# A change to a kernel

A Trainium2 kernel in raw Bass. Each change is traced through the code before it is run; then its result is given, and at the end why.

## The inputs

From the reference program:

~~~python
D_MODEL = 1024
BATCH = 1
SEQ = 512
DEPTH = 2
GRID_W = 64
CTX_LEN = 256
HEAD_DIM = 64
GROUP_W = D_MODEL // 4
N_HEADS = GROUP_W // HEAD_DIM
N_KV_HEADS = N_HEADS // 2
GQ = N_HEADS // N_KV_HEADS
KV_W = N_KV_HEADS * HEAD_DIM
IN_W = 5 * GROUP_W + 2 * (GROUP_W + 2 * KV_W)
SHORT_CONV = 3
CONF_CONV = 31
WINDOW = 128
Q_BLOCK = 128
N_EXPERTS = 16
EXPERT_FF = D_MODEL
CAPACITY_FACTOR = 2
ROPE_THETA = 10000.0
EPS = 1e-6
DEPTH_2 = 1
ROPE_THETA_2 = 500000.0
D_FF = 2816
MLA_HEADS = 8
MLA_Q_RANK = 256
MLA_KV_RANK = 128
MLA_NOPE = 64
MLA_ROPE = 32
MLA_V = 64
MLA_WIDTH = MLA_HEADS * MLA_V
DIFF_HEADS = 4
DIFF_HEAD_DIM = 64
DIFF_ROT = DIFF_HEAD_DIM // 4
DIFF_WIDTH = DIFF_HEADS * 2 * DIFF_HEAD_DIM
IN_SPLITS = (MLA_Q_RANK, MLA_KV_RANK, MLA_ROPE, DIFF_WIDTH, DIFF_WIDTH, DIFF_WIDTH, D_MODEL, D_MODEL)
IN_COLS = sum(IN_SPLITS)
_first_inputs = second_inputs
_narrow_inputs = second_inputs
_drawn_inputs = setup_inputs
def setup_inputs(seed=0):
    out = dict(first_inputs(seed))
    for name, value in second_inputs(seed + 1).items():
        if name != "x":
            out[name + "_2"] = value
    return out
def setup_inputs(seed=0):
    import zlib
    import numpy as np
    out = dict(_drawn_inputs(seed))
    spreads = {}
    factors = {'sink': 8.0,
     'q_norm_g': 8.0,
     'k_norm_g': 8.0,
     'diff_lam_q2_2': 7.208,
     'diff_lam_k2_2': 7.208}
    for name, (base, spread) in spreads.items():
        noise = np.random.default_rng([zlib.crc32(name.encode()), seed]).standard_normal(out[name].shape)
        drawn = base * np.exp(spread * noise) if base else spread * noise
        out[name] = __import__('jax').numpy.asarray(drawn.astype(out[name].dtype))
    for name, factor in factors.items():
        out[name] = (out[name] * factor).astype(out[name].dtype)
    return out
~~~

## The kernel

This version passes the check below. Parts that the changes do not touch are left out, as marked.

~~~python
from contextlib import ExitStack
import numpy as np
import concourse.bass as bass
from concourse import mybir
F32 = mybir.dt.float32
U32 = mybir.dt.uint32
I32 = mybir.dt.int32
F32R = mybir.dt.float32r
BF16 = mybir.dt.bfloat16
ALU = mybir.AluOpType
ACT = mybir.ActivationFunctionType
AX = mybir.AxisListType
P = 128
D = 1024
KD = D // P
SEQ = 512
CTX = 256
ST = SEQ // P
CT = CTX // P
NTOK = SEQ + CTX
LAYERS = 2
HD = 64
HEADS = 4
EPS = 1e-6
GRID_W = 64
EXPERTS = 16
CAP_X = 2 * SEQ // EXPERTS
CAP_C = 2 * CTX // EXPERTS
TAPS_A = 3
TAPS_B = 31
# ... lines 31 to 35 left out
MASKED = -1.0e30
D_FF = 2816
F_CHUNKS = D_FF // P
# ... lines 39 to 43 left out
D_HEADS, D_ROT = 4, 16
# ... lines 45 to 50 left out
class Stage:
    def __init__(self, name, layer=0, bank_uses=(), signals=None, units=(), repeat_units=0, **facts):
        self.name, self.layer, self.facts = name, layer, facts
        self.signals = dict(signals or {})
        for b, n in enumerate(bank_uses):
            if n:
                self.signals[f"bank{b}"] = n
        self.units = list(units)
        self.repeat_units = repeat_units
        self.base = {}
        self.number = 0
    def at(self, signal, n):
        return self.base.get(signal, 0) + n
def place_stages(stages):
    total = {}
    unit = 0
    for number, stage in enumerate(stages):
        stage.number = number
        stage.base = dict(total)
        stage.first_unit = unit
        unit += len(stage.units) + stage.repeat_units
        for name, n in stage.signals.items():
            total[name] = total.get(name, 0) + n
    return total
def heads_of(layer):
    tiles = ST + CT if layer == 0 else ST
    return [(qt, kind, h) for qt in range(tiles) for kind in range(2) for h in range(HEADS)]
def key_tiles(qt, kind):
    context = list(range(ST, ST + CT))
# ... lines 80 to 84 left out
class Steps:
    def __init__(self, eng, sem):
        self.eng, self.sem, self.n, self.turns = eng, sem, 0, 0
# ... lines 88 to 98 left out
    def end_loop(self, turns):
        assert self.n - self.start == self.per_turn, (self.n - self.start, self.per_turn)
        self.n, self.turns = self.start + self.per_turn * turns, 0
def block_one_stages(a):
    stages = []
    def weight_unit(source, cols):
        lo, hi = cols
        def load(slot):
            out = slot.rearrange("p (k n) -> p k n", k=KD)[:, :, 0:hi - lo]
            return out, source[:, lo:hi].rearrange("(k p) n -> p k n", p=P)
        return load
    for l in range(LAYERS):
# ... lines 111 to 116 stand in the diff
            units=[(weight_unit(a["ada_w"][l], (512 * n, 512 * n + 512)), (n % BANKS, n // BANKS))
                   for n in range(n_ada)]))
        for first, last, row in ((0, ST, 0), (ST, ST + CT, 1)):
            stages.append(norm_stage("norm", l, range(first, last), row=row, scale=1, shift=0, store=False))
        n_chunks = CONV_COLS // P
# ... lines 122 to 125 left out
        for lo, hi in spans:
            g = (hi // P) * parts - 1
            units.append((weight_unit(a["w_in"][l], (lo, hi)), (g % BANKS, g // BANKS)))
        stages.append(Stage("conv_in", l, bank_uses=[(groups - b + BANKS - 1) // BANKS for b in range(BANKS)],
                            units=units, parts=parts))
        last_pair = ((all_tiles - 1) % 3 * 2, (all_tiles - 1) // 3)
        stages.append(Stage(
            "qkv", l, bank_uses=[2, 0, 2, 0, 2, 0, all_tiles, all_tiles],
            signals=dict(head_sums=all_tiles, head_roots=all_tiles, qk_ready=all_tiles),
# ... lines 135 to 141 left out
        stages.append(Stage(
            "attend", l, bank_uses=[n_units // 2, 0, n_units // 2, 0, n_units, sum(wide), groups, groups],
            signals=dict(neg_max=n_units, sink_exp=sinks),
            wide=wide))
        stages.append(Stage("conv_out", l, bank_uses=[2], signals=dict(centered=1, squared=2, normed=2)))
# ... lines 147 to 150 left out
        stages.append(Stage(
            "w_out", l, bank_uses=uses, signals=dict(rows_loaded=32),
            units=[(weight_unit(a["w_out"][l], (512 * j, 512 * j + 512)), last_pair) for j in range(2)], tiles=tiles))
        stages.append(norm_stage("norm", l, range(0, ST), row=0, scale=4, shift=3, store=True))
        if l == 0:
            stages.append(norm_stage("norm", l, range(ST, ST + CT), row=1, scale=4, shift=3, store=True))
        stages.append(Stage("route", l, bank_uses=[1, 1, 1 if l == 0 else 0, 1],
                            signals=dict(logit_exp=1, affinity=1, ranked=1), tiles=tiles))
        uses = [EXPERTS + 1, EXPERTS + 1, EXPERTS, 2 * EXPERTS, EXPERTS, 2 * EXPERTS, EXPERTS, EXPERTS]
        stages.append(Stage("experts", l, bank_uses=uses, repeat_units=6 * EXPERTS,
                            signals=dict(gathered0=8 * EXPERTS + 16, gathered1=8 * EXPERTS + 16, scattered=16 * EXPERTS, y_free=EXPERTS + 2,
                                         x_high=2 * (EXPERTS + 1), w_high=12 * EXPERTS, w_split=12 * EXPERTS, half_read=6 * EXPERTS,
                                         act_high=2 * EXPERTS), tiles=tiles))
        stages.append(Stage("combine", l, signals=dict(rows_loaded=32, moe_rows0=16 * (tiles // 2), moe_rows1=16 * (tiles // 2), added=tiles), tiles=tiles))
    return stages
def block_two_stages(a):
# ... lines 167 to 173 left out
    def gain_norm(gain, turned=True, split=False):
        st = norm_stage("norm" if turned else "norm_rows", 0, range(ST), row=0, scale=0, shift=None, store=False)
        st.facts["gain"] = gain
        st.facts["split"] = split
        if split:
            st.signals["h_high"] = 2 * ST
        if not turned:
            st.signals = dict(rows_loaded=16, mean_root=ST)
        return st
    def ffn(which):
        units = []
        for u in range((F_CHUNKS + 3) // 4):
            last = min(F_CHUNKS, 4 * u + 4) - 1
            for n, name in enumerate(("gate", "up")):
                units.append((unit(a[f"ffn{which}_w_{name}_2"], (0, D), (512 * u, 128 * (last + 1))),
                              (2 * (last % 4) + n, last // 4)))
        up = Stage("ffn_up", which, bank_uses=[len(range(b // 2, F_CHUNKS, 4)) for b in range(BANKS)],
                   signals=dict(w_high=2 * F_CHUNKS, w_split=2 * F_CHUNKS), units=units)
        units = []
        for k0 in range(0, F_CHUNKS, 4):
            k1 = min(F_CHUNKS, k0 + 4)
            reader = (BANKS - 1, 0) if k1 == F_CHUNKS else ("down_read", k1 - 1)
            units.append((unit(a[f"ffn{which}_w_down_2"], (k0 * P, k1 * P), (0, D)), reader))
        down = Stage("ffn_down", which, bank_uses=[1] * BANKS, units=units,
                     signals=dict(down_read=F_CHUNKS - 1, w_high=F_CHUNKS, w_split=F_CHUNKS))
# ... lines 199 to 201 left out
    for half in range(2):
        c = 4 * half + 3
        cols = (512 * half, 512 * half + 512)
        merge_units.append((unit(a["w_proj_2"], (0, D), cols), (4 * (c % 2) + 3, c // 2)))
        for n, start in enumerate((GATES, GATES + D)):
            merge_units.append((unit(w_in, (0, D), (start + cols[0], start + cols[1])), (4 * (c % 2) + 2 * n, c // 2)))
    groups = 4 * L_HEADS // 2 + 4 * D_HEADS
    n_units = 2 * groups
# ... lines 210 to 216 stand in the diff
              units=[(unit(w_in, (0, D), (0, LATENT)), ((ST - 1) % 2, (ST - 1) // 2))]),
        Stage("latent_qk", bank_uses=[ST, 0, ST, 0, ST, ST, ST, ST], signals=dict(q_rows=ST, k_rows=ST),
              units=[(unit(a["mla_w_uq_2"], (0, Q_RANK), (0, L_HEADS * L_QK)), (0, ST - 1)),
                     (unit(a["mla_w_ukv_2"], (0, KV_RANK), (0, L_HEADS * (NOPE + L_V))), (2, ST - 1))]),
        Stage("diff_in", bank_uses=[ST, 0, ST, 0, ST, ST], signals=dict(qk_rows=ST),
              units=[(unit(w_in, (0, D), (LATENT + D_W * j, LATENT + D_W * j + D_W)), (0 if j < 2 else 2, ST - 1))
                     for j in range(3)]),
        Stage("attend_two", bank_uses=[n_units // 2] * 4 + [groups // 2] * 4,
              signals=dict(neg_max=n_units, y_sum=4 * D_HEADS, y_root=4 * D_HEADS, y_rows=groups)),
        Stage("merge", bank_uses=[KD // 2] * BANKS, signals=dict(merged=KD), units=merge_units),
        Stage("project", bank_uses=[1, 0, 1, 0, 1, 0, 1, 0],
# ... lines 228 to 230 left out
        Stage("store", signals=dict(stored=16)),
# ... lines 232 to 236 left out
def norm_stage(name, layer, tiles, row, scale, shift, store):
# ... lines 238 to 242 left out
    signals = dict(rows_loaded=32 if shift is not None else 16, mean_root=len(tiles), h_ready=len(tiles))
    if store:
        for q in range(2):
            signals[f"h_stored{q}"] = 16 * len(tiles[q::2])
    return Stage(name, layer, bank_uses=uses, signals=signals, tiles=tiles, row=row, scale=scale, shift=shift, store=store)
def two_blocks_kernel(nc, a, out, stages):
    with ExitStack() as ctx:
        def sb(name, shape, dtype=F32):
            return ctx.enter_context(nc.sbuf_tensor(name, shape, dtype))
        class Semaphores(dict):
            def __missing__(self, name):
                self[name] = ctx.enter_context(nc.semaphore(name))
                return self[name]
        sem = Semaphores()
        mods_rows = [nc.dram_tensor(f"mods_rows{l}", [2, 6 * D], F32).ap() for l in range(LAYERS)]
        h_rows = [nc.dram_tensor(f"h_rows{l}", [NTOK, D], F32).ap() for l in range(LAYERS)]
        moe_rows = [nc.dram_tensor(f"moe_rows{l}", [NTOK, D], F32).ap() for l in range(LAYERS)]
        bank = ctx.enter_context(nc.psum_tensor("bank", [P, BANKS, BANK], F32))
# ... lines 261 to 263 left out
        X = sb("X", [P, ST + CT, D])
        HT_at = (nc.sbuf_base + 31) // 32 * 32
        HT = sb("HT", [P, KD, NTOK])
        ident = sb("ident", [P, P])
        band = sb("band", [P, 2, P])
        mean_of = sb("mean_of", [P, P])
        rope_cos = sb("rope_cos", [P, ST, HD])
        rope_sin = sb("rope_sin", [P, ST, HD])
        head_gain = sb("head_gain", [P, LAYERS, 6, HD])
        conv_a_w = sb("conv_a_w", [P, LAYERS, 2, TAPS_A])
        conv_b_w = sb("conv_b_w", [P, LAYERS, 2, TAPS_B])
        conv_vec = sb("conv_vec", [P, 3, LAYERS, 2])
        sink = sb("sink", [P, LAYERS, HEADS])
        router = sb("router", [P, LAYERS, KD, EXPERTS])
        silu_c = sb("silu_c", [P, KD, 2])
        eps = sb("eps", [P, 1])
# ... lines 280 to 284 left out
        def rounded(name, base, first, *shape):
            return nc.alloc_sbuf_tensor_at(name, [P, *shape], F32R, offset=base + 4 * first)
        low_slots = rounded("low_slots", slots_at, 0, SLOTS, KD, 512)
        at = [0]
        def carve_rounded(name, *shape):
            first = at[0]
            at[0] += int(np.prod(shape))
            assert at[0] <= arena.shape[1], at[0]
            return rounded(name, arena_at, first, *shape)
        def carve(*shape):
            n = int(np.prod(shape))
            v = arena[:, at[0]:at[0] + n]
            at[0] += n
            assert at[0] <= arena.shape[1], at[0]
            if len(shape) == 2:
                return v.rearrange("p (a b) -> p a b", a=shape[0])
            if len(shape) == 3:
                return v.rearrange("p (a b c) -> p a b c", a=shape[0], b=shape[1])
# ... lines 303 to 308 left out
        V = carve(ST + CT, 2 * P)
        h_tok = carve(2, D)
# ... lines 311 to 317 left out
        sig = h_tok.rearrange("p a b -> p (a b)")[:, 0:2 * NTOK].rearrange("p (a b) -> p a b", a=2)
        z_tok = sig
        tap_out = h_tok.rearrange("p a b -> p (a b)")[:, 0:3 * SEQ].rearrange("p (a b) -> p a b", a=3)
# ... lines 321 to 336 left out
        aff = carve(ST + CT, EXPERTS)
# ... lines 338 to 372 left out
        spare = X[:, ST:ST + CT, :].rearrange("p t d -> p (t d)")
# ... lines 374 to 376 left out
        probs2T = spare[:, 2 * SEQ:4 * SEQ].rearrange("p (a n) -> p a n", a=2)
        cos2 = sb("cos2", [P, ST, ANGLES])
        sin2 = sb("sin2", [P, ST, ANGLES])
        lam = sb("lam", [P, 4])
# ... lines 381 to 386 stand in the diff
        angle = h_tok[:, 0, 128:128 + ST * ANGLES].rearrange("p (t n) -> p t n", t=ST)
        whole = h_tok[:, 0, 256:256 + ST * ANGLES].rearrange("p (t n) -> p t n", t=ST)
        lam_in = h_tok[:, 0, 512:512 + 4 * HD].rearrange("p (a n) -> p a n", a=4)
        def at_bank(stage, b, use):
# ... lines 391 to 410 left out
        def enter(eng, stage):
            if stage.number:
                for other in ("scalar", "vector", "gpsimd"):
                    eng.wait_ge(sem[f"{other}_finished"], stage.number)
        def tile_cols(t):
            return slice(t * P, t * P + P)
        block = ctx.enter_context(nc.Block())
        @block.sync
        def _(sp):
            readers = []
            def load(stage, unit, out_in, turn=0):
                out_, in_ = out_in
                if unit >= SLOTS:
# ... lines 424 to 429 stand in the diff
                    load(stage, unit, make(slot_of(unit)))
                    if isinstance(b, int):
                        readers.append((sem[f"full{b}"], at_bank(stage, b, use)))
                    else:
                        readers.append((sem[b], stage.at(b, use + 1)))
                if stage.name != "experts":
                    continue
                l, first = stage.layer, stage.first_unit
# ... lines 438 to 448 left out
                def load_half(expert, u, half):
                    slot = slot_of(first + u).rearrange("p (k n) -> p k n", k=KD)
                    name = "loaded" if half else "half_loaded"
                    rows = slice(KD // 2 * half, KD // 2 * half + KD // 2)
                    sp.dma_start(slot[:, rows, :], part(expert, u % 6)[:, rows, :])\
                        .then_inc(sem[f"{name}{(first + u) % SLOTS}"], 16)
                for u in range(SLOTS):
                    name, value = readers[first + u - SLOTS]
                    sp.wait_ge(name, value)
                    readers.append(None)
                    for half in range(2):
                        load_half(0, u, half)
                def rest_of_pair(pair, last):
                    for u in range(SLOTS, 12 if last else 12 + SLOTS):
                        sp.wait_ge(sem["half_read"], stage.at("half_read", u - SLOTS + 1) + pair * 12)
                        load_half(2 * pair + u // 6, u, 0)
                        b, use = reader(2 * pair + (u - SLOTS) // 6, (u - SLOTS) % 6)
                        sp.wait_ge(sem[f"full{b}"], at_bank(stage, b, use))
                        load_half(2 * pair + u // 6, u, 1)
                with sp.Fori(0, EXPERTS // 2 - 1) as pair:
# ... lines 469 to 471 left out
                for e in range(EXPERTS):
                    for j in range(6):
                        b, use = reader(e, j)
                        readers.append((sem[f"full{b}"], at_bank(stage, b, use)))
        @block.tensor
        def _(pe):
# ... lines 478 to 482 left out
            def ada(st):
                pe.wait_ge(sem["silu_c"], 1)
                for n in range(6 * D // 512):
# ... lines 486 to 489 left out
                    product(bank[0:2, b, :], [(silu_c[:, k, :], w[:, k, :]) for k in range(KD)], sem[f"full{b}"])
            def norm(st):
                for i, t in enumerate(st.facts["tiles"]):
                    pe.wait_ge(sem["h_ready"], st.at("h_ready", i + 1))
                    for half in range(2):
                        b = 2 * (i % 4) + half
                        pe_may_fill(pe, st, b, i // 4)
                        for c in range(4):
                            k = 4 * half + c
                            mm = pe.transpose(bank[:, b, tile_cols(c)], h_tok[:, i % 2, tile_cols(k)], ident[:, :])
                        mm.then_inc(sem[f"full{b}"], 1)
            def conv_in(st):
                parts = st.facts["parts"]
                for c in range(CONV_COLS // P):
# ... lines 504 to 506 left out
                    for part in range(parts):
                        g = c * parts + part
                        b = g % BANKS
                        lo, hi = (0, SEQ) if part == 0 else (SEQ, NTOK)
                        pe_may_fill(pe, st, b, g // BANKS)
                        product(bank[:, b, 0:hi - lo], [(w[:, k, :], HT[:, k, lo:hi]) for k in range(KD)],
                                sem[f"full{b}"])
            def qkv(st):
                def turned(i):
                    pe.wait_ge(sem["qk_ready"], st.at("qk_ready", i + 1))
                    keys_only = st.layer == 1 and i >= ST
                    for kind in range(2):
                        pe_may_fill(pe, st, 6 + kind, i)
                        for c in ([2] if keys_only else range(3)):
                            mm = pe.transpose(bank[:, 6 + kind, tile_cols(c)],
                                              qk_tok[:, i % 2, tile_cols(3 * kind + c)], ident[:, :])
                        mm.then_inc(sem[f"full{6 + kind}"], 1)
                for i in range(ST + CT):
                    b, use = 2 * (i % 3), i // 3
                    lo = 256 if st.layer == 1 and i >= ST else 0
                    pe_may_fill(pe, st, b, use)
                    for j in range(2):
                        pe_wait_unit(pe, st.first_unit + j)
                        w = slot_of(st.first_unit + j).rearrange("p (k n) -> p k n", k=KD)
                        product(bank[:, b + j, lo:512], [(HT[:, k, tile_cols(i)], w[:, k, lo:512]) for k in range(KD)],
                                sem[f"full{b}"] if j else None)
                    if i:
                        turned(i - 1)
                turned(ST + CT - 1)
            def attend(st):
# ... lines 537 to 607 left out
            def w_out(st):
# ... lines 609 to 616 left out
            def route(st):
# ... lines 618 to 637 left out
                pe.transpose(bank[0:n, 3, EXPERTS:2 * EXPERTS], top[0:EXPERTS, 0:n],
                             ident[0:EXPERTS, 0:EXPERTS]).then_inc(sem["full3"], 1)
            def experts(st):
# ... lines 641 to 763 left out
            def diff_in(st):
                def turned(i):
                    pe.wait_ge(sem["qk_rows"], st.at("qk_rows", i + 1))
                    for n in range(2):
                        pe_may_fill(pe, st, 4 + n, i)
                        for c in range(4):
                            mm = pe.transpose(bank[:, 4 + n, tile_cols(c)], qk_diff[:, i % 2, tile_cols(4 * n + c)], ident[:, :])
# ... lines 771 to 782 left out
            def attend_two(st):
                units = units_two()
                def scores(i):
                    kind, qt, h, s = units[i]
                    rows = slice(0, L_QK) if kind == 0 else slice(HD * s, HD * s + HD)
# ... lines 788 to 794 left out
                    pe.matmul(bank[:, b, tile_cols(qt)], ident[:, :], band[:, 1, :], start=False, stop=True)\
                        .then_inc(sem[f"full{b}"], 1)
                def turn_probs(i):
# ... lines 798 to 800 left out
                    for c in range(qt + 1):
                        mm = pe.transpose(bank[:, b, tile_cols(c)], probs2[:, i % 2, tile_cols(c)], ident[:, :])
# ... lines 803 to 814 left out
                def turn_y(g):
# ... lines 816 to 818 left out
                    pe.transpose(bank[:, b, 0:P], y_rows2[:, g % 2, :], ident[:, :]).then_inc(sem[f"full{b}"], 1)
# ... lines 820 to 849 left out
                        w = slot_of(st.first_unit + j).rearrange("p (k n) -> p k n", k=KD)
                        product(bank[:, b + j, :], [(mergedT[:, k, tile_cols(i)], w[:, k, :]) for k in range(KD)],
                                sem[f"full{b}"] if j else None)
            programs = dict(ada=ada, norm=norm, conv_in=conv_in, qkv=qkv, attend=attend, conv_out=conv_out,
                            w_out=w_out, route=route, experts=experts, ffn_up=ffn_up, ffn_down=ffn_down,
# ... lines 855 to 861 stand in the diff
        def _(act):
# ... lines 863 to 869 stand in the diff
                for i, t in enumerate(tiles):
                    step(act.activation(junk[:, :], X[:, t, :], ACT.Square, accum_out=small[:, i:i + 1]))
                    act.activation(small[:, 8 + i:9 + i], small[:, i:i + 1], ACT.Sqrt, bias=eps[:, :],
                                   scale=1.0 / D).then_inc(sem["mean_root"], 1)
                for i, t in enumerate(tiles):
# ... lines 875 to 885 left out
            def conv_in(st):
                parts = st.facts["parts"]
                for c in range(CONV_COLS // P):
# ... lines 889 to 891 left out
                    for part in range(parts):
                        g = c * parts + part
                        b = g % BANKS
                        lo, hi = (0, SEQ) if part == 0 else (SEQ, NTOK)
                        start = part * (SEQ + 2 * PAD_A) + PAD_A
                        act.wait_ge(sem[f"full{b}"], at_bank(st, b, g // BANKS))
                        dst, func = {0: (conv_a_gate[:, half, lo:hi], ACT.Copy),
                                     1: (conv_a_in[:, half, start:start + hi - lo], ACT.Copy),
                                     4: (sig[:, half, lo:hi], ACT.Sigmoid)}[what]
                        act.activation(dst, bank[:, b, 0:hi - lo], func).then_inc(sem[f"free{b}"], 1)
            def qkv(st):
                def take_turned(i):
                    keys_only = st.layer == 1 and i >= ST
                    c0 = 2 if keys_only else 0
                    for kind in range(2):
                        b = 6 + kind
                        act.wait_ge(sem[f"full{b}"], at_bank(st, b, i))
                        act.activation(QKT[:, 3 * kind + c0:3 * kind + 3, tile_cols(i)],
                                       bank[:, b, c0 * P:3 * P].rearrange("p (k n) -> p k n", n=P),
                                       ACT.Copy).then_inc(sem[f"free{b}"], 1)
                for i in range(ST + CT):
                    b, use = 2 * (i % 3), i // 3
                    lo = 256 if st.layer == 1 and i >= ST else 0
                    act.wait_ge(sem[f"full{b}"], at_bank(st, b, use))
                    if i >= 2:
                        act.wait_ge(sem["qk_ready"], st.at("qk_ready", i - 1))
                    z = z_tok[:, i % 2, :].rearrange("p (a n) -> p a n", a=2)
                    act.activation(z[:, :, lo:384], bank[:, b:b + 2, lo:384], ACT.Copy)
                    act.activation(V[:, i, :].rearrange("p (a n) -> p a n", a=2), bank[:, b:b + 2, 384:512],
                                   ACT.Copy).then_inc(sem[f"free{b}"], 1)
                    act.wait_ge(sem["head_sums"], st.at("head_sums", i + 1))
                    act.activation(small[:, 8:14], small[:, 0:6], ACT.Sqrt, bias=eps[:, :],
                                   scale=1.0 / HD).then_inc(sem["head_roots"], 1)
                    if i:
                        take_turned(i - 1)
                take_turned(ST + CT - 1)
            def attend(st):
                units = heads_of(st.layer)
                wide = st.facts["wide"]
                def exponentials(i):
# ... lines 932 to 943 left out
                    if kind == 0:
                        act.activation(small[:, col + 8:col + 9], sink[:, st.layer, h:h + 1], ACT.Exp,
# ... lines 946 to 983 left out
            def experts(st):
# ... lines 985 to 1043 left out
            def angles(st):
                act.wait_ge(sem["lam_sum"], st.at("lam_sum", 1))
                act.activation(lam[:, 0:2], lam[:, 0:2], ACT.Exp).then_inc(sem["lam_exp"], 1)
                act.wait_ge(sem["angles"], st.at("angles", 1))
                act.activation(cos2[:, :, :], cos2[:, :, :], ACT.Sin)
                act.activation(sin2[:, :, :], sin2[:, :, :], ACT.Sin).then_inc(sem["sines"], 1)
# ... lines 1050 to 1163 left out
            programs = dict(init=init, norm=norm, conv_in=conv_in, qkv=qkv, attend=attend, conv_out=conv_out,
# ... lines 1165 to 1172 left out
        def _(dve):
# ... lines 1174 to 1177 left out
            def init(st):
# ... lines 1179 to 1181 left out
            def ada(st):
# ... lines 1183 to 1191 left out
                for b in range(BANKS):
                    dve.wait_ge(sem[f"free{b}"], st.at(f"bank{b}", st.signals[f"bank{b}"]))
# ... lines 1194 to 1197 left out
            def norm(st):
# ... lines 1199 to 1231 left out
            def conv_in(st):
# ... lines 1233 to 1236 left out
                for c in range(4, CONV_COLS // P):
                    what, half = c // 2, c % 2
                    for part in range(parts):
                        b, use = group(c, part)
                        lo, hi = (0, SEQ) if part == 0 else (SEQ, NTOK)
# ... lines 1242 to 1259 left out
            def qkv(st):
                l = st.layer
                for i in range(ST + CT):
# ... lines 1263 to 1271 left out
                    dve.tensor_reduce(small[:, h0:6], sq, AX.X, ALU.add).then_inc(sem["head_sums"], 1)
# ... lines 1273 to 1291 left out
                    for kind in range(2):
# ... lines 1293 to 1296 left out
                        for cols, q in pieces:
# ... lines 1298 to 1300 left out
                            dst = view(qk_tok[:, i % 2, :], "p (j g d) -> p g j d")
# ... lines 1302 to 1308 left out
            def attend(st):
# ... lines 1310 to 1324 left out
                def tap(k):
                    for part, (lo, hi) in enumerate([(0, SEQ)] + ([(SEQ, NTOK)] if l == 0 else [])):
                        start = part * (SEQ + 2 * PAD_B)
                        dst = HT[:, 3, lo:hi]
# ... lines 1329 to 1373 left out
            def w_out(st):
# ... lines 1375 to 1382 left out
            def route(st):
# ... lines 1384 to 1396 left out
                for part, (lo, hi, cap, c0) in enumerate(((0, SEQ, CAP_X, 0), (SEQ, NTOK, CAP_C, CAP_X))):
# ... lines 1398 to 1402 left out
                    dve.tensor_copy(values, bank[0:EXPERTS, b, 0:hi - lo]).then_inc(sem[f"free{b}"], 1)
# ... lines 1404 to 1420 left out
            def experts(st):
# ... lines 1422 to 1478 left out
            def combine(st):
                dve.wait_ge(sem["rows_loaded"], st.at("rows_loaded", 32))
                for i in range(st.facts["tiles"]):
                    q = i % 2
                    dve.wait_ge(sem[f"moe_rows{q}"], st.at(f"moe_rows{q}", 16 * (i // 2 + 1)))
                    h = h_tok[:, q, :]
                    step(dve.tensor_tensor(h, h, mod[:, 0 if i < ST else 1, :], ALU.mult))
                    dve.tensor_tensor(X[:, i, :], X[:, i, :], h, ALU.add).then_inc(sem["added"], 1)
# ... lines 1487 to 1493 left out
            def angles(st):
                dve.wait_ge(sem["tables_loaded"], st.at("tables_loaded", 16 * 5))
                step(dve.tensor_tensor(lam_in[:, 0:2, :], lam_in[:, 0:2, :], lam_in[:, 2:4, :], ALU.mult))
                dve.tensor_reduce(lam[:, 0:2], lam_in[:, 0:2, :], AX.X, ALU.add).then_inc(sem["lam_sum"], 1)
# ... lines 1498 to 1517 left out
                ins.then_inc(sem["angles"], 1)
                dve.wait_ge(sem["lam_exp"], st.at("lam_exp", 1))
# ... lines 1520 to 1580 left out
            def latent_qk(st):
                for i in range(ST):
# ... lines 1583 to 1597 left out
                    dve.tensor_copy(k[:, :, NOPE:L_QK], rot_k[:, i:i + 1, :].broadcast_to([P, L_HEADS, ROT]))\
# ... lines 1599 to 1613 left out
            def attend_two(st):
                units = units_two()
                scales = (L_QK ** -0.5, HD ** -0.5)
                def maximum(i):
# ... lines 1618 to 1621 left out
                    step(dve.tensor_reduce(m, bank[:, b, 0:n], AX.X, ALU.max))
# ... lines 1623 to 1627 left out
                def rows_of_y(g):
# ... lines 1629 to 1640 left out
                    else:
# ... lines 1642 to 1644 left out
                        step(dve.tensor_tensor(squares2[:, :], y, y, ALU.mult))
                        k = g - 4 * L_HEADS // 2
                        dve.tensor_reduce(small[:, 62 + g % 2:63 + g % 2], squares2[:, :], AX.X, ALU.add).then_inc(sem["y_sum"], 1)
# ... lines 1648 to 1674 left out
            def project(st):
                for i in range(ST):
                    b = 2 * i
                    dve.wait_ge(sem[f"full{b}"], at_bank(st, b, 0))
                    dve.tensor_tensor(X[:, i, :], X[:, i, :], flat_bank[:, b * BANK:b * BANK + D], ALU.add)\
                        .then_inc(sem[f"free{b}"], 1)
            programs = dict(init=init, ada=ada, norm=norm, conv_in=conv_in, qkv=qkv, attend=attend, conv_out=conv_out,
                            w_out=w_out, route=route, experts=experts, combine=combine, norm_rows=norm_rows,
                            angles=angles, ffn_up=ffn_up, ffn_down=ffn_down, latent_in=latent_in, latent_qk=latent_qk,
                            diff_in=diff_in, attend_two=attend_two, merge=merge, project=project)
            for st in stages:
                enter(dve, st)
                if st.name in programs:
                    programs[st.name](st)
                dve.memset(done_mark[:, 1:2], 0.0).then_inc(sem["vector_finished"], 1)
        @block.gpsimd
        def _(pool):
# ... lines 1692 to 1713 stand in the diff
                        .then_inc(sem["rows_loaded"], 16)
# ... lines 1715 to 1720 stand in the diff
            def norm(st):
                tiles, row = st.facts["tiles"], st.facts["row"]
                if st.facts["shift"] is not None:
                    load_mods(st, [(row, st.facts["scale"]), (row, st.facts["shift"])])
                if st.facts["store"]:
                    for i, t in enumerate(tiles):
                        pool.wait_ge(sem["h_ready"], st.at("h_ready", i + 1))
                        pool.dma_start(h_rows[st.layer][t * P:(t + 1) * P, :], h_tok[:, i % 2, :])\
# ... lines 1729 to 1733 left out
                pool.wait_ge(sem["rows_loaded"], st.at("rows_loaded", st.signals["rows_loaded"]))
            def angles(st):
                for dst, src in ((positions, a["positions_2"]), (freq, a["freq"]), (lam_in, a["lam_2"]),
                                 (latent_gain[:, :], a["latent_gain"]), (subln[:, :], a["subln_2"])):
                    pool.dma_start(dst, src).then_inc(sem["tables_loaded"], 16)
                pool.wait_ge(sem["tables_loaded"], st.at("tables_loaded", 16 * 5))
            def attend(st):
                l = st.layer
                parts = [(0, SEQ)] + ([(SEQ, NTOK)] if l == 0 else [])
                for part, (lo, hi) in enumerate(parts):
                    n = hi - lo
                    for c, source, weights, taps, pad, dst in (
                            (0, conv_a_in, conv_a_w, TAPS_A, PAD_A, HT[:, 0, lo:hi]),
                            (1, conv_a_in, conv_a_w, TAPS_A, PAD_A, HT[:, 1, lo:hi]),
                            (0, conv_b_in, conv_b_w, TAPS_B, PAD_B, HT[:, 2, lo:hi])):
                        start = part * (SEQ + 2 * pad)
                        def tap(k, dst):
                            return pool.tensor_tensor(dst, source[:, c, start + k:start + k + n],
                                                      weights[:, l, c, k:k + 1].broadcast_to([P, n]), ALU.mult)
                        step.later(tap(0, dst))
                        step.later(tap(1, tap_out[:, 1, 0:n]))
                        for k in range(1, taps):
                            if k + 1 < taps:
                                step.later(tap(k + 1, tap_out[:, (k + 1) % 3, 0:n]))
                            step.wait_for(1 if k + 1 < taps else 0)
                            step.later(pool.tensor_tensor(dst, dst, tap_out[:, k % 3, 0:n], ALU.add))
# ... lines 1760 to 1765 stand in the diff
            def experts(st):
                n = NS if st.facts["tiles"] > ST else CAP_X
                tail = now.bitcast(U32)
                tokens = st.facts["tiles"] * P
                rows, sums = h_rows[st.layer][0:tokens, :], moe_rows[st.layer][0:tokens, :]
# ... lines 1771 to 1800 left out
            def combine(st):
                load_mods(st, [(0, 5), (1, 5)])
                for i in range(st.facts["tiles"]):
                    q = i % 2
                    if i >= 2:
                        pool.wait_ge(sem["added"], st.at("added", i - 1))
                    pool.dma_start(h_tok[:, q, :], moe_rows[st.layer][i * P:(i + 1) * P, :]).then_inc(sem[f"moe_rows{q}"], 16)
                pool.wait_ge(sem["rows_loaded"], st.at("rows_loaded", 32))
# ... lines 1809 to 1822 stand in the diff
    row = np.repeat(np.arange(SEQ // GRID_W), GRID_W).astype(np.float32)
    col = (np.arange(SEQ) % GRID_W).astype(np.float32)
    ar, ac = row[:, None] * inv, col[:, None] * inv
    ang = np.concatenate([ar, ar, ac, ac], axis=-1)
    sign = np.repeat(np.array([-1, 1, -1, 1], np.float32), quarter)
    return np.cos(ang), np.sin(ang) * sign
def host_arrays(i):
    def tiles(v):
        return np.ascontiguousarray(v.reshape(ST, P, -1).transpose(1, 0, 2))
    def by_channel(v):
        v = v.reshape(LAYERS, 2, P, *v.shape[2:])
# ... lines 1834 to 1836 left out
    band = np.stack([np.where(j >= q, 0.0, MASKED), np.where(j <= q, 0.0, MASKED)], 1).astype(np.float32)
    pair = np.stack([i["c"].reshape(D), i["c_ctx"]])
    gains = np.concatenate([np.repeat(i["q_norm_g"][:, None], 4, 1), np.repeat(i["k_norm_g"][:, None], 2, 1)], 1)
    host = dict(
        x=i["x"][0], ctx=i["ctx"][0], c_pair=np.ascontiguousarray(pair.reshape(2, KD, P).transpose(2, 1, 0)),
        ident=np.eye(P, dtype=np.float32), band=band, rope_cos=tiles(cos), rope_sin=tiles(sin),
        head_gain=np.ascontiguousarray(np.broadcast_to(gains[None], (P, LAYERS, 6, HD))),
        conv_a_w=by_channel(i["conv_a_w"].transpose(0, 2, 1)), conv_b_w=by_channel(i["conv_b_w"].transpose(0, 2, 1)),
        conv_vec=np.ascontiguousarray(np.stack([by_channel(i[n]) for n in ("conv_b_b", "conv_ln_g", "conv_ln_b")], 1)),
        sink=np.ascontiguousarray(np.broadcast_to(i["sink"][None], (P, LAYERS, HEADS))),
        router_w=np.ascontiguousarray(i["router_w"].reshape(LAYERS, KD, P, EXPERTS).transpose(2, 0, 1, 3)),
        ada_b=np.ascontiguousarray(np.broadcast_to(i["ada_b"][:, None], (LAYERS, 2, 6 * D))),
        norm_gains=np.ascontiguousarray(np.broadcast_to(
            np.stack([i["norm1_g"], i["norm2_g"]], 1)[:, None], (LAYERS, 2, 2, D))))
# ... lines 1851 to 1853 left out
    def rows(v):
        return np.ascontiguousarray(np.broadcast_to(v[None], (P, *v.shape)))
# ... lines 1856 to 1865 left out
    for name in ("ada_w", "w_in", "w_out", "w_gate", "w_up", "w_down"):
        host[name] = i[name]
    return host
def kernel(**inputs):
# ... lines 1870 to 1874 left out
    for name, v in host.items():
        v = np.ascontiguousarray(v)
        arrays[f"in_{name}_dram"] = v
        dram[name] = nc.dram_tensor(f"in_{name}_dram", v.shape, mybir.dt.from_np(v.dtype), kind="ExternalInput").ap()
    out = nc.dram_tensor("out_dram", (SEQ, D), F32, kind="ExternalOutput").ap()
    stages = [Stage("init")] + block_one_stages(dram) + block_two_stages(dram)
    place_stages(stages)
    two_blocks_kernel(nc, dram, out, stages)
    result = run_bass_kernel_spmd(nc, [arrays], core_ids=[0])
    return result.results[0]["out_dram"].reshape(1, SEQ, D)
~~~

## The check

Each version is built for the chip and then run in the instruction-level simulator with its race detector on. The run must end, and the outputs must be finite and agree with the reference within bounds. A version can fail by a data race, a semaphore race, a deadlock, NaN or inf, wrong values, a read of memory that it has not written, or a refusal by the build. The simulator fills memory that was never written with NaN and refuses most reads of bytes that still belong to an earlier tile. The race detector takes semaphore waits and drains, with what follows from them, as order. Queue order serves between TensorE's matmuls and transposes, except in the row-tile case below; on another engine it does not order a compute instruction's write after an earlier compute instruction's read, whatever the distance. It also counts as data races, when nothing orders them, two engines on one PSUM bank and 32-partition quadrant, reads included; two matmuls from different row tiles of one tiling mode into one bank and quadrant; and two Pool instructions in which different Q7 cores both read or both write the same 16 partitions, the cores being counted from each operand's start partition. A wait on an engine's compute instruction covers its earlier compute instructions. Most reads of SBUF or PSUM bytes last written under another tensor's name are refused, padding included.

## Change 1, to the kernel above

~~~diff
--- before.py
+++ after.py
@@ -111,6 +111,8 @@
         tiles = ST + CT if l == 0 else ST
         all_tiles = ST + CT
         n_ada = 6 * D // 512
+        if l:
+            stages.append(Stage("angles", signals=dict(tables_loaded=16 * 5, angles=1, sines=1, lam_sum=1, lam_exp=1)))
         stages.append(Stage(
             "ada", l, bank_uses=[(n_ada - b + BANKS - 1) // BANKS for b in range(BANKS)],
             signals=dict(rows_loaded=32, mods_rows=1, mods_stored=16),
@@ -210,7 +212,6 @@
     last_pair = (2 * (ST - 1), 0)
     return [
         gain_norm("final_g", turned=False),
-        Stage("angles", signals=dict(tables_loaded=16 * 5, angles=1, sines=1, lam_sum=1, lam_exp=1)),
         gain_norm("ffn1_norm_2", split=True), *ffn(1),
         gain_norm("mix_norm_2"),
         Stage("latent_in", bank_uses=[ST // 2, ST // 2, ST // 2, ST // 2], signals=dict(latent_root=2 * ST, latent_sum=2 * ST, latent=ST),
@@ -381,6 +382,7 @@
         latent_gain = sb("latent_gain", [P, 3])
         subln = sb("subln", [P, 2 * HD])
         squares2 = sb("squares2", [P, 2 * HD])
+        zeros = squares2
         positions = h_tok[:, 0, 0:ST].bitcast(I32)
         pos_f = h_tok[:, 0, 8:8 + ST]
         freq = h_tok[:, 0, 16:16 + ANGLES]
@@ -424,6 +426,7 @@
                     name, value = readers[unit - SLOTS]
                     sp.wait_ge(name, value)
                 sp.dma_start(out_, in_).then_inc(sem[f"loaded{unit % SLOTS}"], 16)
+            sp.dma_start(silu_c[:, :, :], a["c_pair"]).then_inc(sem["c_loaded"], 16)
             for stage in stages:
                 for j, (make, (b, use)) in enumerate(stage.units):
                     unit = stage.first_unit + j
@@ -855,7 +858,8 @@
                             latent_in=latent_in, latent_qk=latent_qk, diff_in=diff_in, attend_two=attend_two,
                             merge=merge, project=project)
             for st in stages:
-                enter(pe, st)
+                if st.name not in ("init", "ada"):
+                    enter(pe, st)
                 if st.name in programs:
                     programs[st.name](st)
         @block.scalar
@@ -863,7 +867,8 @@
             step = Steps(act, sem["scalar_steps"])
             flat_bank = bank[:, :, :].rearrange("p b n -> p (b n)")
             def init(st):
-                act.wait_ge(sem["constants"], CONSTANTS * 16)
+                act.wait_ge(sem["c_loaded"], 16)
+                act.wait_ge(sem["gpsimd_steps"], 1)
                 act.activation(silu_c[:, :, :], silu_c[:, :, :], ACT.Silu).then_inc(sem["silu_c"], 1)
             def norm(st):
                 tiles = st.facts["tiles"]
@@ -1692,22 +1697,7 @@
             step = Steps(pool, sem["gpsimd_steps"])
             def init(st):
                 step(pool.memset(eps[:, :], EPS))
-                count = 0
-                for dst, src in (
-                        (silu_c, a["c_pair"]), (ident, a["ident"]), (band, a["band"]), (rope_cos, a["rope_cos"]),
-                        (rope_sin, a["rope_sin"]), (head_gain, a["head_gain"]), (conv_a_w, a["conv_a_w"]),
-                        (conv_b_w, a["conv_b_w"]), (conv_vec, a["conv_vec"]), (sink, a["sink"]), (router, a["router_w"])):
-                    pool.dma_start(dst[tuple([slice(None)] * len(dst.shape))], src).then_inc(sem["constants"], 16)
-                    count += 1
-                pool.dma_start(X[:, 0:ST, :], a["x"].rearrange("(t p) d -> p t d", p=P)).then_inc(sem["constants"], 16)
-                pool.dma_start(X[:, ST:ST + CT, :], a["ctx"].rearrange("(t p) d -> p t d", p=P)).then_inc(sem["constants"], 16)
-                assert count + 2 == CONSTANTS
-                pool.wait_ge(sem["constants"], CONSTANTS * 16)
-                step(pool.memset(h_tok[:, 0, :], 0.0))
-                for l in range(LAYERS):
-                    for t in range(ST + CT if l == 0 else ST):
-                        pool.dma_start(moe_rows[l][t * P:(t + 1) * P, :], h_tok[:, 0, :]).then_inc(sem["moe_cleared"], 16)
-                pool.wait_ge(sem["moe_cleared"], 16 * (ST + CT + ST))
+                step(pool.memset(zeros[:, :], 0.0))
             def load_mods(st, rows):
                 for n, (row, comp) in enumerate(rows):
                     pool.dma_start(mod[:, n, :], mods_rows[st.layer][row, comp * D:comp * D + D].partition_broadcast(P))\
@@ -1715,6 +1705,16 @@
             def ada(st):
                 pool.dma_start(ada_bias[0:2, :], a["ada_b"][st.layer]).then_inc(sem["rows_loaded"], 16)
                 pool.dma_start(norm_gain[0:2, :, :], a["norm_gains"][st.layer]).then_inc(sem["rows_loaded"], 16)
+                if st.layer == 0:
+                    constants = (
+                        (ident, a["ident"]), (band, a["band"]), (rope_cos, a["rope_cos"]), (rope_sin, a["rope_sin"]),
+                        (head_gain, a["head_gain"]), (conv_a_w, a["conv_a_w"]), (conv_b_w, a["conv_b_w"]),
+                        (conv_vec, a["conv_vec"]), (sink, a["sink"]), (router, a["router_w"]))
+                    for dst, src in constants:
+                        pool.dma_start(dst[tuple([slice(None)] * len(dst.shape))], src).then_inc(sem["constants"], 16)
+                    for lo, hi, src in ((0, ST, a["x"]), (ST, ST + CT, a["ctx"])):
+                        pool.dma_start(X[:, lo:hi, :], src.rearrange("(t p) d -> p t d", p=P)).then_inc(sem["constants"], 16)
+                    pool.wait_ge(sem["constants"], 16 * (len(constants) + 2))
                 pool.wait_ge(sem["mods_rows"], st.at("mods_rows", 1))
                 pool.dma_start(mods_rows[st.layer], HT[0:2, :, :].rearrange("p k n -> p (k n)")).then_inc(sem["mods_stored"], 16)
                 pool.wait_ge(sem["mods_stored"], st.at("mods_stored", 16))
@@ -1760,6 +1760,14 @@
                         step.wait_for(0)
                         other = conv_vec[:, 0, l, 0:1].broadcast_to([P, n]) if taps == TAPS_B else conv_a_gate[:, c, lo:hi]
                         step(pool.tensor_tensor(dst, dst, other, ALU.add if taps == TAPS_B else ALU.mult))
+            def qkv(st):
+                if st.layer:
+                    return
+                for l in range(LAYERS):
+                    for t in range(ST + CT if l == 0 else ST):
+                        pool.dma_start(moe_rows[l][t * P:(t + 1) * P, :].rearrange("p (a b) -> p a b", b=P),
+                                       zeros[:, :].unsqueeze(1).broadcast_to([P, KD, P])).then_inc(sem["moe_cleared"], 16)
+                pool.wait_ge(sem["moe_cleared"], 16 * (ST + CT + ST))
             def w_out(st):
                 load_mods(st, [(0, 2), (1, 2)])
                 pool.wait_ge(sem["rows_loaded"], st.at("rows_loaded", 32))
@@ -1809,14 +1817,13 @@
             def store(st):
                 pool.dma_start(out.rearrange("(t p) d -> p t d", p=P), X[:, 0:ST, :]).then_inc(sem["stored"], 16)
                 pool.wait_ge(sem["stored"], 16)
-            programs = dict(init=init, ada=ada, norm=norm, attend=attend, w_out=w_out, experts=experts,
+            programs = dict(init=init, ada=ada, norm=norm, qkv=qkv, attend=attend, w_out=w_out, experts=experts,
                             combine=combine, store=store, norm_rows=norm, angles=angles)
             for st in stages:
                 enter(pool, st)
                 if st.name in programs:
                     programs[st.name](st)
                 pool.memset(done_mark[:, 2:3], 0.0).then_inc(sem["gpsimd_finished"], 1)
-CONSTANTS = 13
 def rope_tables():
     quarter = HD // 4
     inv = np.float32(10000.0) ** (-np.arange(quarter, dtype=np.float32) / np.float32(quarter))
~~~

### Trace

1. The hunks in order:
   - Stage list: `angles` now stands before `ada` of layer 1, and is deleted after `final_g`.
   - Buffers: `zeros = squares2`, [P, 128] F32.
   - Sync: `silu_c` is loaded on SP with the new semaphore `c_loaded`.
   - Tensor: no `enter` for `init` and `ada`.
   - Scalar: `init` waits `c_loaded` and `gpsimd_steps` instead of `constants`.
   - Pool `init`: keeps the memset of `eps`, adds one of `zeros`, and loses the 13 loads, the `h_tok` memset and the `moe_rows` clears.
   - Pool `ada`, layer 0: 12 loads and a wait on `constants`.
   - Pool `qkv`, layer 0: the `moe_rows` clears from `zeros`, with `moe_cleared`.
   - `qkv` is registered and `CONSTANTS` is deleted.

2. Where does `angles` fall? The list for `l == 1` becomes combine(0), angles, ada(1). `place_stages` numbers it and gives bases from totals; its signals occur once, so `tables_loaded` runs 0 to 80 with five DMAs of 16. It has no units and no bank uses, so slot and bank numbering stay put.

3. Does `angles` overwrite live bytes, or lose its results in layer 1? Its inputs `positions`, `freq`, `lam_in` and the views `angle`, `whole` lie in `h_tok[:, 0, ...]`. The earlier user is combine(0), where DVE reads `h_tok[:, q, :]`. Pool enters `angles` only with `vector_finished` at its number, and that increment follows the last `added` instruction on DVE. The results go to `cos2`, `sin2`, `lam`, `latent_gain`, `subln`, each with its own `sb(...)`. No printed block-one line writes any of them. `X` context rows, which layer 1 still needs, appear in no printed line of `angles`. Its DVE lines 1498 to 1517 are left out and are not guessed at.

4. After `angles`, ada(1) on Pool and DVE enters behind all three finish counts, so `h_tok` scratch has been read by then. In block two, `final_g` and `ffn1_norm_2` become neighbours. ACT, DVE and Pool each run `enter` between them, and their `rows_loaded` bases come from `place_stages`. Reuse of `small`, `X` and gain rows is separated by that.

5. `silu_c`: SP issues `sp.dma_start(silu_c[:, :, :], a["c_pair"])` first, shape [128, 8, 2] on both sides. ACT waits `c_loaded` 16, the full increment of one DMA, which by the Trainium skill's DMA page means all the data landed. The Silu then runs in place and raises `silu_c` to 1; PE waits for 1. No other visible writer of `silu_c` remains.

6. Can ACT's `gpsimd_steps >= 1` be met by different increments? The first is from the memset of `eps`; the second is from the memset of `zeros` on the same engine. Both increments come from Pool memsets issued in program order. The body of `Steps.__call__` is left out, yet the plain form is used throughout for dependent instructions (DVE's `step(tensor_tensor(h, h, mod...))` before the add that reads `h`), so it waits on its own count. The second increment therefore comes after the first, and a wait of 1 is met by the `eps` memset.

7. PE without `enter`, layer 0. `ada` has number 1. PE waits `silu_c`, its weight units and the bank-fill condition; no earlier stage in the printed code fills a bank. `full{b}` counts rise before DVE has entered `ada`, which is harmless because counts persist. PE reads neither `ident` nor `X` there. At the first norm, number 2, PE does enter, with all three finish counts at 2.

8. PE without `enter`, layer 1. Does it run into experts(0) or combine(0)? `if st.name not in ("init", "ada")` still makes PE enter `angles`, which waits for everything through combine(0). Only ada(1) against `angles` can overlap. PE then writes `bank[0:2, b, :]` and reads slots and `silu_c`; the printed ACT and DVE lines of `angles` touch only SBUF: `lam`, `lam_in`, `cos2`, `sin2`. No bank meeting appears. `silu_c` is read, never rewritten.

9. Layer 0 loads in `ada`. The removed block carried the wait of 13 × 16 = 208 on Pool, and ACT's wait for the same count. The new list has ten constants plus `X` in two parts: 12 × 16 = 192, equal to `16 * (len(constants) + 2)`. The thirteenth was `silu_c`, now on SP. Pool waits for 192 before its `gpsimd_finished` for stage 1, so norm on ACT, DVE and PE finds `ident` and `X` landed. `eps` is memset before the finish count of stage 0.

10. Could those loads overwrite something `ada` uses? DVE needs `ada_bias` and `norm_gain`, whose definitions are left out. `X` and the constants were already loaded before `ada` in the old version and read after it, so an alias would have destroyed them there. Could the extra wait block? `rows_loaded` DMAs are issued ahead of it, so DVE still reaches `mods_rows`, and nothing the 12 loads need comes from DVE. If DVE's `init` (lines 1179 to 1181, left out) waited on `constants`, Pool could never enter `ada`; no printed line has such a wait.

11. The clears. `zeros[:, :].unsqueeze(1).broadcast_to([P, KD, P])` is [128, 8, 128] with step 0 in the middle. The destination, rearranged with b=128, is [128, 8, 128] too. Each destination element is named once, and the Trainium skill's DMA page allows a source to repeat. Partition stays in dim 0 on the SBUF side. Runs are 512 bytes, 1024 per DMA and 64 per engine: small.

12. Ten DMAs (6 for layer 0, 4 for layer 1) give 160, which is `16 * (ST + CT + ST)`. The full total is awaited on Pool in qkv(0), before experts(0) scatters. In qkv(1) the function returns at once. `zeros` was written in Pool `init` under the same tensor; the next writer, DVE's `squares2` in `attend_two`, comes many `enter` calls later, after the reads completed. `h_tok`, busy as `z_tok` in qkv, is no longer the source.

13. The dropped `h_tok` memset: did any reader need those zeros? Only `h_tok[:, 0, :]` was zeroed, never half 1, while printed readers alternate over `i % 2`; norm's transposes wait `h_ready`, combine's reads wait `moe_rows{q}`. The printed uses have their own writers.

14. Weighing: no fault follows from the printed lines. The riskiest access is PE's early `ada`, closed in layer 1 by its `enter` at `angles` and in layer 0 by `silu_c`. Residual doubt lies in left-out lines of DVE `init` and `angles`, and in any unseen use of `CONSTANTS`. The forecast is a pass.

Verdict before the run: it passes the check (chance of passing: 83 in 100).

### Result

The version passed the check.

## Why change 1 passed

A near version failed with a data race:

~~~text
RaceCondition: Single-core race (core 0)
READ(eps) without proper synchronization with prior op WRITE(eps) which is Pool instruction #5, but this READ is only synchronized with Pool instructions through #4.
Prior Instruction I-16692 :  PL Memset out=[dt.float32@eps_set:[[1, 128], [1, 1]]] mode=Const constant=897988541  update:S[gpsimd_steps]++1
Current Instruction I-9784 : ACT Activation out=[dt.float32@done_mark_set:[[4, 128], [1, 1]]] in=[dt.float32@eps_set:[[1, 128], [1, 1]], 0, 1, 0] func=ActivationFunctionType.Copy  update:S[scalar_finished]++1
~~~

From that version to this one:

~~~diff
--- before.py
+++ after.py
@@ -869,4 +869,5 @@
             def init(st):
                 act.wait_ge(sem["c_loaded"], 16)
+                act.wait_ge(sem["gpsimd_steps"], 1)
                 act.activation(silu_c[:, :, :], silu_c[:, :, :], ACT.Silu).then_inc(sem["silu_c"], 1)
             def norm(st):
~~~

The pass holds most narrowly at ACT's first stage. `enter` waits only `if stage.number:`, so stage 0 gets no wait on the other engines.

Before the change, ACT's `init` waited for `CONSTANTS * 16`. Those loads stood after `step(pool.memset(eps[:, :], EPS))` on Pool, and ACT's order against `eps` likely came from that wait. The change moves `silu_c` to SP, and `c_loaded` says nothing about Pool.

The near version's message names the pair. The write is Pool Memset I-16692 on `eps`, constant 897988541, the bits of 1e-6, which raises `gpsimd_steps`. The read is ACT Activation I-9784, a Copy from `eps` to `done_mark` that raises `scalar_finished`. That read was synchronized with Pool only through #4, and the write is #5.

The one differing line, `act.wait_ge(sem["gpsimd_steps"], 1)`, waits on the count the memset raises, so the read follows the write. The message gives the rule: the read must be synchronized with the write. Later stages have `gpsimd_finished` through `enter`, where it is printed. The loads moved to `ada` are covered by `pool.wait_ge(sem["constants"], 16 * (len(constants) + 2))`, 192, before Pool's finish mark.

On a chip. No chip run of this version is shown, and a pass in the simulator leaves that open.

The trace in hindsight. The forecast was right. Step 6 examined the decisive wait, but only as a possible semaphore race; it never named what the wait protects, ACT's Copy from `eps` into `done_mark` in stage 0. Step 9's remark that `eps` is set before Pool's finish count covers later stages only, and step 14 called PE's early `ada` the riskiest access instead.

Step 13 is false in "printed readers alternate over `i % 2`": `lam_in` is a fixed view of `h_tok[:, 0, 512:...]`, read by DVE in `angles` after `tables_loaded` reaches 80.

Step 6 guessed the body of `Steps`; step 4 took ACT's `enter` from left-out lines. The pass settles in the simulator the doubts about DVE's `init` and a leftover `CONSTANTS`.

To carry over. When a startup wait is replaced by a narrower one, list every buffer the old wait ordered, including one read only by a stage's finish mark. Check the first stage separately when its entry wait is skipped.
